# A change to a kernel

A Trainium2 kernel in raw Bass. Each change is traced through the code before it is run; then its result is given, and at the end why.

## The inputs

From the reference program:

~~~python
D_MODEL = 1024
BATCH = 1
SEQ = 512
DEPTH = 1
CHUNK = 64
Q_BLOCK = 128
N_HEADS = 8
QK_NOPE_DIM = 64
QK_ROPE_DIM = 32
V_HEAD_DIM = 64
Q_LORA_RANK = 512
KV_LORA_RANK = 256
MLA_WIDTH = N_HEADS * V_HEAD_DIM
ROPE_THETA = 10000.0
POOL_WINDOWS = (2, 4, 8, 16)
N_POOL_GROUPS = len(POOL_WINDOWS)
POOL_WIDTH = D_MODEL // 2
POOL_GROUP_DIM = POOL_WIDTH // N_POOL_GROUPS
MIX_WIDTH = MLA_WIDTH + POOL_WIDTH
IN_COLS = Q_LORA_RANK + KV_LORA_RANK + QK_ROPE_DIM + POOL_WIDTH
D_FF = 2816
LN_EPS = 1e-5
RMS_EPS = 1e-6
N_SUBLAYERS = 3
ALPHA = (2.0 * DEPTH) ** 0.25
BETA = (8.0 * DEPTH) ** -0.25
kernel_name = "hybrid_mla_multiscale_pool_macaron_deepnorm_adaln"
_drawn_inputs = setup_inputs
def setup_inputs(seed: int = 0) -> dict:
    key = jax.random.key(seed)
    ks = jax.random.split(key, 24)
    f32 = jnp.float32
    def nrm(k, shape, scale):
        return jax.random.normal(k, shape, f32) * scale
    x = jax.random.normal(ks[0], (BATCH, SEQ, D_MODEL), f32)
    c = jax.random.normal(ks[1], (BATCH, D_MODEL), f32)
    offsets = jax.random.randint(ks[2], (BATCH, 1), 0, 1024, dtype=jnp.int32)
    positions = offsets + jnp.arange(SEQ, dtype=jnp.int32)[None, :]
    return {
        'x': x,
        'c': c,
        'positions': positions,
        'ln_in_g': 1.0 + nrm(ks[3], (D_MODEL,), 0.02),
        'ln_in_b': nrm(ks[4], (D_MODEL,), 0.02),
        'w_ada': nrm(ks[5], (DEPTH, D_MODEL, N_SUBLAYERS * 3 * D_MODEL), 0.5 * D_MODEL ** -0.5),
        'b_ada': nrm(ks[6], (DEPTH, N_SUBLAYERS * 3 * D_MODEL), 0.02),
        'ffn1_w_in': nrm(ks[7], (DEPTH, D_MODEL, 2 * D_FF), D_MODEL ** -0.5),
        'ffn1_w_out': nrm(ks[8], (DEPTH, D_FF, D_MODEL), BETA * D_FF ** -0.5),
        'w_in': nrm(ks[9], (DEPTH, D_MODEL, IN_COLS), D_MODEL ** -0.5),
        'q_norm_g': 1.0 + nrm(ks[10], (DEPTH, Q_LORA_RANK), 0.02),
        'kv_norm_g': 1.0 + nrm(ks[11], (DEPTH, KV_LORA_RANK), 0.02),
        'w_uq': nrm(ks[12], (DEPTH, Q_LORA_RANK, N_HEADS * (QK_NOPE_DIM + QK_ROPE_DIM)), Q_LORA_RANK ** -0.5),
        'w_ukv': nrm(ks[13], (DEPTH, KV_LORA_RANK, N_HEADS * (QK_NOPE_DIM + V_HEAD_DIM)), KV_LORA_RANK ** -0.5),
        'pool_w': nrm(ks[14], (DEPTH, N_POOL_GROUPS, POOL_GROUP_DIM, POOL_GROUP_DIM), POOL_GROUP_DIM ** -0.5),
        'pool_b': nrm(ks[15], (DEPTH, N_POOL_GROUPS, POOL_GROUP_DIM), 0.02),
        'pool_scale': 1.0 + nrm(ks[16], (DEPTH, POOL_WIDTH), 0.02),
        'w_out': nrm(ks[17], (DEPTH, MIX_WIDTH, D_MODEL), BETA * MIX_WIDTH ** -0.5),
        'ffn2_w_in': nrm(ks[18], (DEPTH, D_MODEL, 2 * D_FF), D_MODEL ** -0.5),
        'ffn2_w_out': nrm(ks[19], (DEPTH, D_FF, D_MODEL), BETA * D_FF ** -0.5),
        'post_ln_g': 1.0 + nrm(ks[20], (DEPTH, N_SUBLAYERS, D_MODEL), 0.02),
        'post_ln_b': nrm(ks[21], (DEPTH, N_SUBLAYERS, D_MODEL), 0.02),
    }
def setup_inputs(seed=0):
    import zlib
    import numpy as np
    out = dict(_drawn_inputs(seed))
    spreads = {}
    factors = {'ln_in_g': 3.003,
     'ln_in_b': 2.864,
     'b_ada': 5.94,
     'q_norm_g': 8.0,
     'kv_norm_g': 8.0,
     'w_uq': 5.049,
     'pool_b': 8.0,
     'pool_scale': 8.0}
    for name, (base, spread) in spreads.items():
        noise = np.random.default_rng([zlib.crc32(name.encode()), seed]).standard_normal(out[name].shape)
        drawn = base * np.exp(spread * noise) if base else spread * noise
        out[name] = __import__('jax').numpy.asarray(drawn.astype(out[name].dtype))
    for name, factor in factors.items():
        out[name] = (out[name] * factor).astype(out[name].dtype)
    return out
~~~

## The kernel

This version passes the check below. Parts that the changes do not touch are left out, as marked.

~~~python
import math
from contextlib import ExitStack
import numpy as np
import concourse.bass as bass
from concourse import mybir
P = 128
TOK = 512
D = 1024
KD = D // P
D_FF = 2816
FT = D_FF // P
HEADS, NOPE, ROPE, VDIM = 8, 64, 32, 64
QR, KVR = 512, 256
KQ, KKV = QR // P, KVR // P
WINDOWS = (2, 4, 8, 16)
NPG = len(WINDOWS)
PADW = 16
CHUNK = 64
# ... lines 19 to 24 stand in the diff
LEAD = 3
# ... lines 26 to 31 stand in the diff
DOWN = DPM * KD
N_PROJ = 2 + 1 + KQ + NPG
MIX = N_PROJ + 1 + 1 + HEADS // 2 + KD
F1 = 0
F1_DOWN = F1 + UP
MX = F1_DOWN + DOWN
U_KNOPE = MX + N_PROJ
U_V = U_KNOPE + 1
U_UQ = U_V + 1
# ... lines 41 to 45 left out
C_LNG = 0
C_LNB = C_LNG + 4 * KD
C_BADA = C_LNB + 4 * KD
C_QG = C_BADA + 9 * KD
# ... lines 50 to 53 left out
C_SIGN = C_FREQ + 1
C_RCNT = C_SIGN + 1
C_ID = C_RCNT + PADW
COLS = C_ID + P
ADA = 9 * KD
# ... lines 59 to 92 left out
def split_next(base, i):
    if base != F1:
        return base + i + LEAD
    if i < SLOTS:
        return EARLY + i
    return i + LEAD if i + LEAD >= EARLY + SLOTS else None
def up_bank(f, t):
    if f == 0:
        return 2 * t if t < EARLY // 2 else 2 * ((t - EARLY // 2) % 2)
# ... lines 102 to 107 left out
def build(nc, xT, wunits, ada_w, c_rows, pos_rows, cols_dram, pool_w, outT):
    F32, F32R, BF16, I32 = (mybir.dt.float32, mybir.dt.float32r, mybir.dt.bfloat16, mybir.dt.int32)
    ALU, ACT, AX = mybir.AluOpType, mybir.ActivationFunctionType, mybir.AxisListType
    ADD, SUB, MUL = ALU.add, ALU.subtract, ALU.mult
    with ExitStack() as ctx:
        def sb(name, shape, dt=F32, where=ctx):
            return where.enter_context(nc.sbuf_tensor(name, shape, dt))
        def sem(name):
            return ctx.enter_context(nc.semaphore(name))
        cols = sb("cols", [P, COLS])
        mod = sb("mod", [P, ADA])
        modb = sb("modb", [P, ADA])
# ... lines 120 to 123 left out
        h_hi = sb("h_hi", [P, KD, TOK], F32R)
        h_lo = sb("h_lo", [P, KD, TOK], F32R)
        x = sb("x", [P, KD, TOK])
# ... lines 127 to 129 left out
        act_t = sb("act_t", [P, 2, TOK])
        s_sum = sb("s_sum", [P, TOK])
        q_sum = sb("q_sum", [P, TOK])
        sq = sb("sq", [P, 2, TOK])
        var = sb("var", [P, TOK])
        y0 = sb("y0", [P, TOK])
        tmp = sb("tmp", [P, TOK])
        rstd = sb("rstd", [P, TOK])
        shift = sb("shift", [P, TOK])
        scale1 = sb("scale1", [P, 3, KD])
        G = sb("G", [P, 3, KD])
# ... lines 141 to 148 stand in the diff
        ident = cols[:, C_ID:C_ID + P]
        def parts(n, lo, hi):
            if SLOTS <= n < EARLY:
                return w_hi_early[:, n - SLOTS, lo:hi], w_lo_early[:, n - SLOTS, lo:hi]
            return w_hi[:, w_slot(n), lo:hi], w_lo[:, w_slot(n), lo:hi]
        with ExitStack() as start:
            ada_first = sb("ada_first", [P, FIRST_RING, D], F32, start)
# ... lines 156 to 162 stand in the diff
            trstd = sb("trstd", [P, QB], F32, start)
            tshift = sb("tshift", [P, QB], F32, start)
        ffn_ctx = ExitStack()
        a_hi1 = sb("a_hi1", [P, FT, TOK], F32R, ffn_ctx)
        a_lo1 = sb("a_lo1", [P, FT, TOK], F32R, ffn_ctx)
        c_act = sb("c_act", [P, D], F32, ffn_ctx)
# ... lines 169 to 171 left out
        cqn_hi = sb("cqn_hi", [P, KQ, TOK], F32R, mix_ctx)
        cqn_lo = sb("cqn_lo", [P, KQ, TOK], F32R, mix_ctx)
        ckvn_hi = sb("ckvn_hi", [P, KKV, TOK], F32R, mix_ctx)
        ckvn_lo = sb("ckvn_lo", [P, KKV, TOK], F32R, mix_ctx)
        ckv = sb("ckv", [P, KKV, TOK], F32, mix_ctx)
        cq = sb("cq", [P, KQ, TOK], F32, mix_ctx)
        u = sb("u", [P, NPG, PADW + TOK], F32, mix_ctx)
        wsum = sb("wsum", [P, 2, PADW + TOK], F32, mix_ctx)
        Q = sb("Q", [P, HEADS, TOK], F32, mix_ctx)
        K = sb("K", [P, HEADS, TOK], F32, mix_ctx)
        V = sb("V", [P, QB, HEADS * VDIM], F32, mix_ctx)
        pt_even = sb("pt_even", [P, QB, TOK], F32, mix_ctx)
        poolw = sb("poolw", [P, NPG * P], F32, mix_ctx)
        nmax = sb("nmax", [P, HEADS * QB], F32, mix_ctx)
        psums = sb("psums", [P, HEADS * QB], F32, mix_ctx)
        pinv = sb("pinv", [P, HEADS * QB], F32, mix_ctx)
        mix_ctx.close()
        ffn_ctx = ExitStack()
        a_hi2 = sb("a_hi2", [P, FT, TOK], F32R, ffn_ctx)
        a_lo2 = sb("a_lo2", [P, FT, TOK], F32R, ffn_ctx)
        ffn_ctx.close()
        prob = cq
        PT = [pt_even[:, :, :], u[:, :, PADW:PADW + TOK]]
        kr = V[:, 1, :]
        rope_t = tmp
        pos_i = V[:, 0, :].bitcast(I32)
        ang, turns, k1, k2, r1, r2, r3 = (Q[:, j, :] for j in range(7))
        bank = [ctx.enter_context(nc.psum_tensor(f"bank{b}", [P, TOK], F32)) for b in range(8)]
        Y0, MEAN, SQR = 4, 6, 7
        s_cols, s_pos = sem("cols_loaded"), sem("pos_loaded")
        s_c, s_poolw = sem("c_loaded"), sem("poolw_loaded")
        s_x = [sem(f"x_loaded{i}") for i in range(X_LOADS)]
        s_ada1 = [sem(f"ada_first_loaded{i}") for i in range(FIRST_RING)]
        s_raw = [sem(f"raw_loaded{i}") for i in range(SLOTS)]
        s_ada = [sem(f"ada_loaded{i}") for i in range(2)]
        s_adadone = sem("ada_tiles_done")
        s_cact = sem("c_act_ready")
        s_ones, s_pad = sem("ones_ready"), sem("pad_ready")
        s_hi, s_lo = sem("w_hi_done"), sem("w_lo_done")
        s_used = sem("units_used")
# ... lines 212 to 221 stand in the diff
        s_cc = [sem(f"shift_copied{p}") for p in range(4)]
        s_xs = [sem(f"x_shifted{p}") for p in range(4)]
        s_acc = [sem(f"sums_done{p}") for p in range(4)]
        s_st = [sem(f"stats_done{p}") for p in range(4)]
        s_rq = [sem(f"root_act{p}") for p in range(4)]
        s_rv = [sem(f"root_dve{p}") for p in range(4)]
        s_nx = [sem(f"normal_steps{p}") for p in range(4)]
        s_hf = [sem(f"h_full{p}") for p in range(4)]
        s_hh = [sem(f"h_hi_done{p}") for p in range(4)]
        s_hl = [sem(f"h_lo_done{p}") for p in range(4)]
# ... lines 232 to 256 left out
        T_Q = T_V + QB
        T_PL = T_Q + HEADS
        T_END = T_PL + NPG
        BY = (["a"] * 2 + ["d"] + ["a"] * KQ + ["d"] * NPG + ["ad"] * (HEADS // 2) + ["a"] * QB
# ... lines 261 to 277 left out
        def res_done(p):
            return (s_res[p], KD) if p else (s_tfree, KD)
        def attn_steps():
            n = HEADS * QB
            for k in range(n + 6):
                yield (k, k if k < n else None, k - 1 if 0 <= k - 1 < n else None,
                       k - 3 if 0 <= k - 3 < n else None,
                       (k - 4) // QB if (k - 4) % QB == QB - 1 and 0 <= k - 4 < n else None,
                       (k - 5) // QB if (k - 5) % QB == QB - 1 and 0 <= k - 5 < n else None)
        @block.sync
        def _(sp):
            sp.dma_start(cols[:], cols_dram).then_inc(s_cols, 16)
# ... lines 290 to 293 left out
            sp.dma_start(c_act[:], c_rows).then_inc(s_c, 16)
            def unit(n):
                slot, width = n % SLOTS, unit_width(n)
                if n >= SLOTS:
                    sp.wait_ge(s_lo, n - SLOTS + 1)
                sp.dma_start(raw[:, slot, 0:width], wunits[n][:, 0:width]).then_inc(s_raw[slot], 16)
            def ada(a):
                if a >= 2:
# ... lines 302 to 315 stand in the diff
                unit(n)
            for i in range(RING_TILES - 2):
                if split_next(F1, i) is not None:
                    unit(split_next(F1, i) + SLOTS)
                ada(i + 2)
            for n in range(split_next(F1, RING_TILES - 3) + SLOTS + 1, MX + SLOTS + LEAD):
                unit(n)
            sp.wait_ge(s_adadone, ADA)
# ... lines 324 to 326 left out
            for n in range(MX + SLOTS + LEAD, UNITS):
                unit(n)
            for m in range(KD):
                sp.wait_ge(s_hh[3], m + 1)
# ... lines 331 to 333 left out
        def _(pe):
            mm = nc.tensor.matmul
            def mm3(out, lhs, rhs, first, last):
                (lh, ll), (rh, rl) = lhs, rhs
                mm(out, lh, rh, start=first, stop=False)
                mm(out, lh, rl, start=False, stop=False)
                return mm(out, ll, rh, start=False, stop=last)
            def w(n, col):
                return parts(n, col, col + P)
            def h(k):
                return h_hi[:, k, :], h_lo[:, k, :]
            def first_units(base, p):
                for j in range(3):
                    pe.wait_ge(s_lo, base + j + 1)
                for k in range(KD):
                    pe.wait_ge(s_hh[p], k + 1)
                    for j in range(3):
                        wh, wl = w(base + j, k * P)
                        mm(bank[j][:], wh, h_hi[:, k, :], start=k == 0, stop=False)
                        mm(bank[j][:], wl, h_hi[:, k, :], start=False, stop=False)
                    pe.wait_ge(s_hl[p], k + 1)
                    for j in range(3):
                        wh, _ = w(base + j, k * P)
                        last = mm(bank[j][:], wh, h_lo[:, k, :], start=False, stop=k == KD - 1)
                        if k == KD - 1:
                            last.then_inc(s_used, 1)
            def whole_unit(n, out):
                for k in range(KD):
                    last = mm3(out, w(n, k * P), h(k), k == 0, k == KD - 1)
                last.then_inc(s_used, 1)
            def up(base, f, t, halves=range(2)):
                for j in halves:
                    n = base + 2 * t + j
                    pe.wait_ge(s_lo, n + 1)
                    if j == 0 and t >= 2:
                        pe.wait_ge(s_prod[f], t - 2 if f == 0 and t < EARLY // 2 + 2 else t - 1)
                    whole_unit(n, bank[up_bank(f, t) + j][:])
            def transpose_x(k):
                if k >= 2:
                    pe.wait_ge(s_tfree, k - 1)
                for t in range(QB):
                    last = nc.tensor.transpose(bank[6 + k % 2][:, t * P:(t + 1) * P],
                                               x_tok[:, t, k * P:(k + 1) * P], ident)
                last.then_inc(s_tp, 1)
            def early_units():
                pe.wait_ge(s_cols, 16)
                for k in range(KD):
                    if k % (KD // X_LOADS) == 0:
                        pe.wait_ge(s_x[k * X_LOADS // KD], 16)
                    for t in range(QB):
                        last = nc.tensor.transpose(bank[2 * t + k // 4][:, k % 4 * P:(k % 4 + 1) * P],
                                                   x[:, k, t * P:(t + 1) * P], ident)
# ... lines 386 to 395 stand in the diff
                            mm3(bank[k][:], w(k, kk * P), h(kk), kk == 0, False)
                    pe.wait_ge(s_hh[0], k + 1)
                    for j in range(min(k + 1, EARLY)):
# ... lines 399 to 412 stand in the diff
                mm(bank[MEAN][:], ones_t[:], x[:, 0, :], start=True, stop=True).then_inc(s_cm[p], 1)
            def stats_begin(p):
                pe.wait_ge(s_acc[p], 2 * (KD - 2))
                mm(bank[MEAN][:], ones_d[:], s_sum[:], start=True, stop=False)
                mm(bank[SQR][:], ones_d[:], q_sum[:], start=True, stop=False)
            def stats_end(p):
                pe.wait_ge(s_e[p], KD)
                mm(bank[MEAN][:], ones_d[:], x[:, KD - 1, :], start=False, stop=True).then_inc(s_st[p], 1)
                pe.wait_ge(s_sq[p], KD)
                mm(bank[SQR][:], ones_d[:], sq[:, (KD - 1) % 2, :], start=False, stop=True)\
                    .then_inc(s_st[p], 1)
            def down_tile(base, per, p, rhs, k_last, m, ready):
                y = bank[Y0 + m % 2][:]
                for j in range(per):
# ... lines 427 to 430 left out
                    for kk in range(k_last if j == per - 1 else KD):
# ... lines 432 to 438 left out
                        last = mm3(y, w(n, kk * P), rhs(k), k == 0,
                                   j == per - 1 and kk == k_last - 1)
                    last.then_inc(s_used, 1)
# ... lines 442 to 445 left out
            def ffn(base, f, p, a_hi, a_lo):
                if f == 0:
                    early_units()
                    for t in range(EARLY // 2, FT):
# ... lines 450 to 463 left out
            for t in range(3, N_PROJ):
# ... lines 465 to 468 left out
                if t == 4:
                    pe.wait_ge(s_msum, 1)
                    mm(bank[MEAN][:], ones_t[:], s_sum[:], start=True, stop=True).then_inc(s_mst, 1)
                if t == 7:
                    pe.wait_ge(s_msum, KQ)
                    mm(bank[SQR][:], ones_t[:], q_sum[:], start=True, stop=True).then_inc(s_mst, 1)
            pe.wait_ge(s_lo, U_KNOPE + 1)
            pe.wait_ge(s_ll, KKV)
            for j in range(HEADS // 2):
                t = T_KN + j
                emptied(pe, t - 4)
                for k in range(KKV):
                    last = mm3(bank[t % 4][:], w(U_KNOPE, (k * 4 + j) * P),
                               (ckvn_hi[:, k, :], ckvn_lo[:, k, :]), k == 0, k == KKV - 1)
                last.then_inc(s_used if j == HEADS // 2 - 1 else s_grp, 1)
            pe.wait_ge(s_lo, U_V + 1)
            for j in range(QB):
                t = T_V + j
                emptied(pe, t - 4)
                for k in range(KKV):
                    c0 = k * HEADS * VDIM
                    last = mm3(bank[t % 4][:],
# ... lines 491 to 493 left out
                last.then_inc(s_used if j == QB - 1 else s_grp, 1)
            for hd in range(HEADS):
# ... lines 496 to 499 left out
                for k in range(KQ):
                    last = mm3(bank[t % 4][:], w(U_UQ + hd // 2, (hd % 2 * KQ + k) * P),
                               (cqn_hi[:, k, :], cqn_lo[:, k, :]), k == 0, k == KQ - 1)
                last.then_inc(s_used if hd % 2 else s_grp, 1)
# ... lines 504 to 512 left out
            for step, k, _, kt, hv, _ in attn_steps():
# ... lines 514 to 520 left out
                if kt is not None:
# ... lines 522 to 528 left out
                    for j in range(i + 1):
                        last = nc.tensor.transpose(out[:, j * P:(j + 1) * P],
                                                   prob[:, kt % 3, j * P:(j + 1) * P], ident)
                    last.then_inc(s_t, 1)
                if hv is not None:
                    pe.wait_ge(s_te, QB * (hv + 1))
# ... lines 535 to 537 left out
                    for j in range(QB):
                        last = mm(bank[hv // 2 % 2][r0:r0 + VDIM, j * P:],
                                  V[:, j, hv * VDIM:(hv + 1) * VDIM], PT[hv % 2][:, j, j * P:],
                                  start=j == 0, stop=j == QB - 1)
                    last.then_inc(s_pv, 1)
# ... lines 543 to 545 left out
        def act_hi(act, n):
            slot, width = n % SLOTS, unit_width(n)
            act.wait_ge(s_raw[slot], 16 * (n // SLOTS + 1))
            if n >= EARLY:
                act.wait_ge(s_used, w_before(n))
            nc.scalar.activation(parts(n, 0, width)[0], raw[:, slot, 0:width], ACT.Copy)\
                .then_inc(s_hi, 1)
        def dve_lo(dve, n):
# ... lines 554 to 556 left out
            nc.vector.tensor_tensor(lo, raw[:, slot, 0:width], hi.bitcast(F32), SUB).then_inc(s_lo, 1)
        @block.scalar
        def _(act):
            fn = nc.scalar.activation
            def root(p, mean_at):
                act.wait_ge(s_st[p], mean_at)
                fn(tmp[:], bank[MEAN][:], ACT.Square).then_inc(s_rq[p], 1)
                act.wait_ge(s_rv[p], 1)
                fn(y0[:], var[:], ACT.Ln).then_inc(s_rq[p], 1)
                act.wait_ge(s_rq[p], 2)
                fn(y0[:], y0[:], ACT.Exp, scale=-0.5).then_inc(s_rq[p], 1)
            def preload(n, func):
                act.wait_ge(s_ones, 3)
                fn(unused[:, n:n + 1], halfpi[:], func)
            def h_split(p):
                for m in range(KD):
                    act.wait_ge(s_hf[p], m + 1)
                    fn(h_hi[:, m, :], act_t[:, m % 2, :], ACT.Copy).then_inc(s_hh[p], 1)
            def square(p, m):
                if m == 0:
                    return
                if m == 1:
                    act.wait_ge(s_xs[p], 1)
                    fn(q_sum[:], x[:, 0, :], ACT.Square).then_inc(s_sq[p], 1)
# ... lines 581 to 583 left out
                fn(sq[:, m % 2, :], x[:, m, :], ACT.Square).then_inc(s_sq[p], 1)
            def up(base, f, a_hi):
                for t in range(FT + 1):
                    if t < FT and split_next(base, 2 * t) is not None:
                        act_hi(act, split_next(base, 2 * t))
                    if t >= 1:
                        act.wait_ge(s_prod[f], t)
                        fn(a_hi[:, t - 1, :], act_t[:, (t - 1) % 2, :], ACT.Copy).then_inc(s_ah[f], 1)
                    if t < FT:
# ... lines 593 to 595 left out
                        fn(act_t[:, t % 2, :], bank[up_bank(f, t)][:], ACT.Silu).then_inc(s_silu[f], 1)
                        if split_next(base, 2 * t + 1) is not None:
                            act_hi(act, split_next(base, 2 * t + 1))
            def ffn(base, f, p, a_hi):
                up(base, f, a_hi)
                for m in range(KD):
                    for j in range(DPM):
                        n = base + UP + DPM * m + j + LEAD
                        if j == DPM - 1 and m < KD - 1:
                            square(p, m)
                        if n < UNITS:
                            act_hi(act, n)
                preload(2 + f, ACT.Ln)
                square(p, KD - 1)
# ... lines 610 to 636 stand in the diff
                act.wait_ge(s_used, MX + t + 1)
                fn(dst, bank[t % 4][:], ACT.Copy)
                fn(sq_dst, bank[t % 4][:], ACT.Square).then_inc(s_eva, 1)
                act_hi(act, MX + t + LEAD)
            def rms_root(which):
                act.wait_ge(s_mv, 4 * which + 1)
                fn(y0[:], var[:], ACT.Ln).then_inc(s_ma, 1)
                act.wait_ge(s_ma, 2 * which + 1)
                fn(y0[:], y0[:], ACT.Exp, scale=-0.5).then_inc(s_ma, 1)
            latent(0, ckv[:, 0, :], s_sum[:])
            latent(1, ckv[:, 1, :], sq[:, 0, :])
            act_hi(act, MX + 2 + LEAD)
# ... lines 649 to 653 left out
            for j in range(KKV):
                act.wait_ge(s_full, j + 1)
                fn(ckvn_hi[:, j, :], ckv[:, j, :], ACT.Copy).then_inc(s_lh, 1)
            act.wait_ge(s_msum, 2)
            latent(6, cq[:, 3, :], sq[:, 1, :])
            act_hi(act, MX + 7 + LEAD)
            rms_root(1)
            for j in range(KQ):
                act.wait_ge(s_full, KKV + j + 1)
                fn(cqn_hi[:, j, :], cq[:, j, :], ACT.Copy).then_inc(s_lh, 1)
            act_hi(act, MX + 8 + LEAD)
            act_hi(act, MX + 9 + LEAD)
            act_hi(act, MX + 10 + LEAD)
            for j in range(HEADS // 2):
                t = T_KN + j
                group_ready(act, t)
                fn(K[0:NOPE, 2 * j, :], bank[t % 4][0:NOPE, :], ACT.Copy).then_inc(s_eva, 1)
            act_hi(act, U_KNOPE + LEAD)
            act.wait_ge(s_rope, ROPE_STEPS)
            fn(rope_t[64:96, :], r1[64:96, :], ACT.Abs).then_inc(s_ropet, 1)
            act.wait_ge(s_ropet, 1)
            act.wait_ge(s_cols, 16)
            fn(rope_t[64:96, :], rope_t[64:96, :], ACT.Sin, scale=-1.0,
               bias=halfpi[64:96, :]).then_inc(s_ropet, 1)
            fn(rope_t[96:128, :], r1[96:128, :], ACT.Sin,
               scale=cols[96:128, C_SIGN:C_SIGN + 1]).then_inc(s_ropet, 1)
            for j in range(QB):
# ... lines 681 to 684 left out
                fn(V[:, j, :], bank[t % 4][:], ACT.Copy).then_inc(s_eva, 1)
# ... lines 686 to 688 left out
            for hd in range(HEADS):
                t = T_Q + hd
                group_ready(act, t)
                fn(Q[0:NOPE, hd, :], bank[t % 4][0:NOPE, :], ACT.Copy).then_inc(s_eva, 1)
                if hd % 2:
                    act_hi(act, U_UQ + hd // 2 + LEAD)
            for g in range(NPG):
                act.wait_ge(s_evd, sum("d" in b for b in BY[:T_PL + g + 1]))
                fn(h_hi[:, HEADS // 2 + g, :], act_t[:, g % 2, :], ACT.Copy).then_inc(s_ph, 1)
            for step, k, _, kt, _, hm in attn_steps():
                if k is not None:
# ... lines 700 to 703 left out
                    fn(prob[:, k % 3, 0:(i + 1) * P], bank[4 + k % 3][:, 0:(i + 1) * P], ACT.Exp,
                       bias=nmax[:, k:k + 1], accum_out=psums[:, k:k + 1]).then_inc(s_exp, 1)
                if kt is not None:
# ... lines 707 to 710 left out
                    fn(PT[hd % 2][:, 0:i + 1, i * P:(i + 1) * P],
                       bank[7 if kt % 2 == 0 else 3][:, 0:(i + 1) * P]
                       .rearrange("p (j n) -> p j n", n=P), ACT.Copy).then_inc(s_te, 1)
                if hm is not None:
                    act.wait_ge(s_pv, hm + 1)
                    r0 = VDIM * (hm % 2)
                    fn(h_hi[r0:r0 + VDIM, hm // 2, :], bank[hm // 2 % 2][r0:r0 + VDIM, :],
                       ACT.Copy).then_inc(s_mh, 1)
            for m in range(KD):
                act_hi(act, U_OUT + m + LEAD)
# ... lines 721 to 727 left out
            for m in range(KD):
                act.wait_ge(s_nx[3], 2 * m + 2)
                fn(x[:, m, :], x[:, m, :], ACT.Identity, scale=cols[:, C_LNG + 3 * KD + m:C_LNG + 3 * KD + m + 1],
                   bias=cols[:, C_LNB + 3 * KD + m:C_LNB + 3 * KD + m + 1]).then_inc(s_hh[3], 1)
        @block.vector
        def _(dve):
            tt, ts, stt, cp = (nc.vector.tensor_tensor, nc.vector.tensor_scalar,
                               nc.vector.scalar_tensor_tensor, nc.vector.tensor_copy)
            junk_ring = var[:].bitcast(BF16)
            junks = [var[:].bitcast(BF16), tmp[:].bitcast(BF16)]
            def ada(slot_ap, loaded, t, prev_done, junk=junk_ring):
                dve.wait_ge(*loaded)
                if prev_done is not None:
                    dve.wait_ge(s_adadone, prev_done)
                stt(junk, slot_ap, 1.0, c_act[:], MUL, MUL, accum_out=mod[:, t:t + 1])\
                    .then_inc(s_adadone, 1)
            def ada_ring_tile(a):
                ada(ada_ring[:, a % 2, :], (s_ada[a % 2], 16 * (a // 2 + 1)), ADA_FIRST + a, ADA_FIRST + a)
            ncol = [0]
            def col(ins):
                ins.then_inc(s_col, 1)
                ncol[0] += 1
                dve.wait_ge(s_col, ncol[0])
            def c8(c):
                return cols[:, c:c + KD]
            def add_bias(a, b):
                col(tt(modb[:, a:b], mod[:, a:b], cols[:, C_BADA + a:C_BADA + b], ADD))
            def derive_in(s):
                sh, sc = 3 * KD * s, 3 * KD * s + KD
                add_bias(sh, sh + 2 * KD)
                col(ts(scale1[:, s, :], modb[:, sc:sc + KD], 1.0, None, ADD))
# ... lines 759 to 774 stand in the diff
                stt(tmp[:], tmp[:], -0.5, var[:], MUL, MUL).then_inc(s_rv[p], 1)
                dve.wait_ge(s_rv[p], 3)
                stt(rstd[:], tmp[:], 1.5, y0[:], ADD, MUL).then_inc(s_rv[p], 1)
                dve.wait_ge(s_rv[p], 4)
                stt(shift[:], bank[MEAN][:], -1.0, rstd[:], MUL, MUL).then_inc(s_rv[p], 1)
            def h_full(p, m):
                dve.wait_ge(s_nx[p], 2 * m + 2)
                if m >= 2:
                    dve.wait_ge(s_hl[p], m - 1)
                ts(act_t[:, m % 2, :], x[:, m, :], G[:, p, m:m + 1], B[:, p, m:m + 1], MUL, ADD)\
                    .then_inc(s_hf[p], 1)
            def normalise(p, h_too=True):
                dve.wait_ge(s_rv[p], 4)
                def a(m):
                    tt(x[:, m, :], x[:, m, :], rstd[:], MUL).then_inc(s_nx[p], 1)
                def b(m):
                    if m == 0:
                        dve.wait_ge(s_rv[p], 5)
                    dve.wait_ge(s_nx[p], 2 * m + 1)
                    tt(x[:, m, :], x[:, m, :], shift[:], ADD).then_inc(s_nx[p], 1)
# ... lines 795 to 801 left out
            def residual(p, m, ready_at):
# ... lines 803 to 810 left out
                stt(x[:, m, :], bank[Y0 + m % 2][:], gate[:, p - 1, m:m + 1], x[:, m, :], MUL, ADD)\
                    .then_inc(s_e[p], 1)
            def product(base, f, t):
                dve.wait_ge(s_silu[f], t + 1)
                dve.wait_ge(s_used, base + 2 * t + 2)
                tt(act_t[:, t % 2, :], act_t[:, t % 2, :], bank[up_bank(f, t) + 1][:], MUL)\
                    .then_inc(s_prod[f], 1)
            def ffn(base, f, p):
# ... lines 819 to 827 left out
                if f == 0:
                    dve.wait_ge(s_adadone, ADA_FIRST + 2 * FT)
# ... lines 830 to 832 left out
                for m in range(KD):
# ... lines 834 to 841 left out
                            ada_ring_tile(a)
                    if f == 0 and m == KD - 3:
                        dve.wait_ge(s_adadone, ADA)
                        derive_in(2)
                        derive_gate(2)
# ... lines 847 to 860 stand in the diff
                nroot[0] += 1
                dve.wait_ge(s_tv, nroot[0])
            rt(ts(tvar[:], meanvar[:, :, 1], LN_EPS, None, ADD))
            rt(ts(ttmp[:].bitcast(I32), tvar[:].bitcast(I32), 1, None, ALU.logical_shift_right))
            rt(ts(trstd[:].bitcast(I32), ttmp[:].bitcast(I32), -1.0, float(ROOT_MAGIC), MUL, ADD))
            for i in range(ROOT_NEWTON):
                rt(tt(ttmp[:], trstd[:], trstd[:], MUL))
                rt(stt(ttmp[:], ttmp[:], -0.5, tvar[:], MUL, MUL))
# ... lines 869 to 886 stand in the diff
            def lo_after(n):
                dve_lo(dve, n + LEAD)
            def rms_newton(which, src, scale):
                dve.wait_ge(s_mst, which + 1)
                b = 4 * which
                ts(var[:], src, scale, RMS_EPS, MUL, ADD).then_inc(s_mv, 1)
                dve.wait_ge(s_ma, 2 * which + 2)
                tt(tmp[:], y0[:], y0[:], MUL).then_inc(s_mv, 1)
                dve.wait_ge(s_mv, b + 2)
                stt(tmp[:], tmp[:], -0.5, var[:], MUL, MUL).then_inc(s_mv, 1)
                dve.wait_ge(s_mv, b + 3)
                stt(rstd[:], tmp[:], 1.5, y0[:], ADD, MUL).then_inc(s_mv, 1)
# ... lines 899 to 907 left out
            def nearest(dst, src, scale):
                rp(ts(dst, src, scale, MAGIC, MUL, ADD))
                rp(ts(dst, dst, -MAGIC, None, ADD))
            def reduce_angle(r):
                nearest(turns, r, 1.0 / (2.0 * math.pi))
                for part in TWO_PI_PARTS:
                    rp(stt(r, turns, -part, r, MUL, ADD))
            def rope_angles():
                dve.wait_ge(s_pos, 16)
                rp(cp(ang, pos_i))
                rp(ts(ang, ang, cols[:, C_FREQ:C_FREQ + 1], None, MUL))
                nearest(k1, ang, 2.0 ** -12)
                rp(stt(r1, k1, -2.0 ** 12, ang, MUL, ADD))
                nearest(k2, k1, 2.0 ** -10)
                rp(stt(k1, k2, -2.0 ** 10, k1, MUL, ADD))
            def rope_high_parts():
                rp(ts(r2, k1, PI12_PARTS[0], None, MUL))
                reduce_angle(r2)
                rp(stt(r2, k1, PI12_PARTS[1], r2, MUL, ADD))
                rp(ts(r3, k2, PI22_PARTS[0], None, MUL))
                reduce_angle(r3)
                rp(stt(r3, k2, PI22_PARTS[1], r3, MUL, ADD))
            def rope_sum():
                rp(tt(r1, r1, r2, ADD))
                rp(tt(r1, r1, r3, ADD))
# ... lines 933 to 956 left out
            for j in range(KQ):
                stt(cq[:, j, :], cq[:, j, :], qg[:, j:j + 1], rstd[:], MUL, MUL).then_inc(s_full, 1)
# ... lines 959 to 970 left out
            tt(kr[64:128, :], kr[64:128, :], rope_t[64:128, :], MUL).then_inc(s_krp, 1)
            dve.wait_ge(s_krp, 1)
            cp(act_t[64:96, 0, :], kr[96:128, :]).then_inc(s_krp, 1)
            dve.wait_ge(s_krp, 2)
            tt(act_t[64:96, 1, :], act_t[64:96, 0, :], kr[64:96, :], ADD).then_inc(s_krp, 1)
            lo_after(U_V)
            for hd in range(HEADS):
# ... lines 978 to 984 left out
                tt(Q[64:96, hd, :], b[64:96, :], rope_t[64:96, :], MUL).then_inc(s_qp, 1)
                tt(act_t[64:96, hd % 2, :], b[96:128, :], rope_t[96:128, :], MUL).then_inc(s_evd, 1)
                if hd % 2:
                    lo_after(U_UQ + hd // 2)
            for g in range(NPG):
# ... lines 990 to 995 left out
                ts(act_t[:, g % 2, :], bank[t % 4][:], cols[:, C_PB + g:C_PB + g + 1],
                   cols[:, C_PS + g:C_PS + g + 1], ADD, MUL).then_inc(s_evd, 1)
            for step, k, kn, _, _, hm in attn_steps():
                if k is not None:
                    i = k % QB
# ... lines 1001 to 1006 left out
                if kn is not None:
                    i = kn % QB
# ... lines 1009 to 1012 left out
                    ts(pr, pr, pinv[:, kn:kn + 1], None, MUL).then_inc(s_p, 1)
                if hm is not None:
                    dve.wait_ge(s_mh, hm + 1)
                    r0 = VDIM * (hm % 2)
                    tt(h_lo[r0:r0 + VDIM, hm // 2, :], bank[hm // 2 % 2][r0:r0 + VDIM, :],
                       h_hi[r0:r0 + VDIM, hm // 2, :].bitcast(F32), SUB).then_inc(s_ml, 1)
            for m in range(KD):
                lo_after(U_OUT + m)
                residual(2, m, U_OUT + m + 1)
            root(2, 2)
            normalise(2)
            ffn(F2, 1, 3)
# ... lines 1025 to 1043 stand in the diff
                    .then_inc(s_hl[p], 1)
            def h_split(p):
# ... lines 1046 to 1052 stand in the diff
                tt(a_lo[:, t, :], act_t[:, t % 2, :], a_hi[:, t, :].bitcast(F32), SUB)\
                    .then_inc(s_al[f], 1)
            def sums(p):
                pool.wait_ge(s_cc[p], 1)
                pool.wait_ge(*res_done(p - 1))
                for m in range(KD):
                    tt(x[:, m, :], x[:, m, :], shift[:], SUB).then_inc(s_xs[p], 1)
                for m in range(1, KD - 1):
                    pool.wait_ge(s_e[p], m + 1)
                    if m == 1:
                        pool.wait_ge(s_xs[p], 1)
                        tt(s_sum[:], x[:, 0, :], x[:, 1, :], ADD).then_inc(s_acc[p], 1)
                    else:
                        pool.wait_ge(s_acc[p], 2 * m - 2)
                        tt(s_sum[:], s_sum[:], x[:, m, :], ADD).then_inc(s_acc[p], 1)
                    pool.wait_ge(s_sq[p], m + 1)
                    tt(q_sum[:], q_sum[:], sq[:, m % 2, :], ADD).then_inc(s_acc[p], 1)
            def ffn(f, p, a_hi, a_lo):
                for t in range(FT):
                    a_split(f, a_hi, a_lo, t)
                sums(p)
            nc.gpsimd.memset(ones_t[:], 1.0 / P).then_inc(s_ones, 1)
# ... lines 1075 to 1085 stand in the diff
            nc.gpsimd.memset(u[:, :, 0:PADW], 0.0).then_inc(s_pad, 1)
            pool.wait_ge(s_eva, 2)
            tt(s_sum[:], s_sum[:], sq[:, 0, :], ADD).then_inc(s_msum, 1)
            pool.wait_ge(s_eva, 4)
            tt(q_sum[:], q_sum[:], sq[:, 1, :], ADD).then_inc(s_msum, 1)
            for j in range(KKV):
                pool.wait_ge(s_lh, j + 1)
                tt(ckvn_lo[:, j, :], ckv[:, j, :], ckvn_hi[:, j, :].bitcast(F32), SUB)\
                    .then_inc(s_ll, 1)
            for j in (2, 3):
                pool.wait_ge(s_eva, 3 + j)
                pool.wait_ge(s_msum, j)
                tt(q_sum[:], q_sum[:], sq[:, j % 2, :], ADD).then_inc(s_msum, 1)
# ... lines 1099 to 1103 left out
            def windows(g):
                pool.wait_ge(s_pad, 1)
                pool.wait_ge(s_evd, 2 + g)
                src, end = u[:, g, :], PADW + TOK
                for d in range(g + 1):
                    s, dst = 1 << d, wsum[:, d % 2, :]
                    win(tt(dst[:, 2 * s - 1:end], src[:, 2 * s - 1:end], src[:, s - 1:end - s], ADD))
                    src = dst
                wn, mean = WINDOWS[g], wsum[:, (g + 1) % 2, :]
                win(ts(mean[:, PADW:], src[:, PADW:], 1.0 / wn, 0.0, MUL, ADD))
                win(tt(mean[:, PADW:PADW + wn], src[:, PADW:PADW + wn],
                       cols[:, C_RCNT:C_RCNT + wn], MUL))
                win(tt(u[:, g, PADW:], mean[:, PADW:], u[:, g, PADW:], SUB))
                assert nwin[0] == POOLED[g]
            windows(0)
            for j in range(KQ):
                pool.wait_ge(s_lh, KKV + j + 1)
                tt(cqn_lo[:, j, :], cq[:, j, :], cqn_hi[:, j, :].bitcast(F32), SUB).then_inc(s_ll, 1)
            for g in range(1, NPG):
                windows(g)
            for hd in range(HEADS):
                pool.wait_ge(s_evd, sum("d" in b for b in BY[:T_Q + hd + 1]))
                tt(Q[64:96, hd, :], Q[64:96, hd, :], act_t[64:96, hd % 2, :], ADD).then_inc(s_q, 1)
            for g in range(NPG):
                pool.wait_ge(s_ph, g + 1)
                tt(h_lo[:, HEADS // 2 + g, :], act_t[:, g % 2, :],
                   h_hi[:, HEADS // 2 + g, :].bitcast(F32), SUB).then_inc(s_pl, 1)
# ... lines 1131 to 1133 left out
def kernel(**inputs):
# ... lines 1135 to 1170 left out
    cols = np.concatenate([
# ... lines 1172 to 1191 left out
~~~

## The check

Each version is built for the chip and then run in the instruction-level simulator with its race detector on. The run must end, and the outputs must be finite and agree with the reference within bounds. A version can fail by a data race, a semaphore race, a deadlock, NaN or inf, wrong values, a read of memory that it has not written, or a refusal by the build. The simulator fills memory that was never written with NaN and refuses most reads of bytes that still belong to an earlier tile.

## Change 1, to the kernel above

~~~diff
--- before.py
+++ after.py
@@ -19,6 +19,7 @@
 QB = TOK // P
 ALPHA = 2.0 ** 0.25
 LN_EPS, RMS_EPS = 1e-5, 1e-6
+SUM_EPS = LN_EPS / ALPHA ** 2
 SM_SCALE = (NOPE + ROPE) ** -0.5
 MASKED = -3.0e38
 SLOTS = 4
@@ -26,6 +27,7 @@
 EARLY = 6
 FIRST_RING = 12
 X_LOADS = 4
+BN_PARTS = 2
 UNIT = KD * P
 UP = 2 * FT
 DPM = 3
@@ -141,8 +143,9 @@
         B0 = scale1
         B = sb("B", [P, 3, KD])
         gate = sb("gate", [P, 3, KD])
-        ag = sb("ag", [P, 3, KD])
-        ab = sb("ab", [P, 3, KD])
+        mod_pair = sb("mod_pair", [P, KD, 2])
+        bias_pair = sb("bias_pair", [P, KD, 2])
+        first_col = sb("first_col", [P, KD, 2])
         ones_t = sb("ones_t", [P, P])
         ones_d = sb("ones_d", [P, P])
         margin = sb("margin", [P, 16])
@@ -156,7 +159,7 @@
             x_tok = sb("x_tok", [P, QB, D], F32, start)
             w_hi_early = sb("w_hi_early", [P, EARLY - SLOTS, UNIT], F32R, start)
             w_lo_early = sb("w_lo_early", [P, EARLY - SLOTS, UNIT], F32R, start)
-            bn6 = sb("bn6", [P, QB, 2, 6], F32, start)
+            bn6 = sb("bn6", [P, QB, BN_PARTS, 6], F32, start)
             meanvar = sb("meanvar", [P, QB, 2], F32, start)
             tvar = sb("tvar", [P, QB], F32, start)
             ttmp = sb("ttmp", [P, QB], F32, start)
@@ -212,10 +215,10 @@
         s_col = sem("derived_columns")
         s_out = sem("out_stored")
         s_bn, s_tv = sem("x_stats"), sem("x_root")
-        s_xna, s_xnd = sem("x_normal_act"), sem("x_normal_dve")
+        s_xna = sem("x_normal")
         s_tok = sem("x_token_major")
         s_tp, s_tfree = sem("x_transposed"), sem("x_copied")
-        s_fc, s_agb = sem("first_columns"), sem("residual_columns")
+        s_fc, s_bp = sem("first_columns"), sem("bias_pairs")
         s_e = [sem(f"e_done{p}") for p in range(4)]
         s_sq = [sem(f"sq_done{p}") for p in range(4)]
         s_cm = [sem(f"tile0_mean{p}") for p in range(4)]
@@ -302,14 +305,14 @@
                     sp.wait_ge(s_adadone, ADA_FIRST + a - 1)
                 sp.dma_start(ada_ring[:, a % 2, :], ada_w[ADA_FIRST + a]).then_inc(s_ada[a % 2], 16)
             for k in range(KD):
+                if k < EARLY:
+                    unit(k)
                 for i, t in enumerate((KD + k, k)):
                     a = 2 * k + i
                     if a >= FIRST_RING:
                         sp.wait_ge(s_adadone, a - FIRST_RING + 1)
                     sp.dma_start(ada_first[:, a % FIRST_RING, :], ada_w[t])\
                         .then_inc(s_ada1[a % FIRST_RING], 16)
-                if k < EARLY:
-                    unit(k)
             for a in range(2):
                 ada(a)
             for n in range(EARLY, EARLY + SLOTS):
@@ -386,10 +389,13 @@
                         if k % 4 == 3:
                             last.then_inc(s_tok, 1)
                 pe.wait_ge(s_xna, QB)
-                pe.wait_ge(s_xnd, QB)
-                transpose_x(0)
-                transpose_x(1)
+                for k in range(KD // 2):
+                    transpose_x(k)
                 for k in range(KD - 1):
+                    if k:
+                        pe.wait_ge(s_hl[0], k)
+                        for j in range(min(k, EARLY)):
+                            mm(bank[j][:], w(j, (k - 1) * P)[0], h_lo[:, k - 1, :], start=False, stop=False)
                     if k < EARLY:
                         pe.wait_ge(s_lo, k + 1)
                         for kk in range(k):
@@ -399,14 +405,13 @@
                         wh, wl = w(j, k * P)
                         mm(bank[j][:], wh, h_hi[:, k, :], start=k == 0, stop=False)
                         mm(bank[j][:], wl, h_hi[:, k, :], start=False, stop=False)
-                    if k + 2 < KD:
-                        transpose_x(k + 2)
-                    pe.wait_ge(s_hl[0], k + 1)
-                    for j in range(min(k + 1, EARLY)):
-                        mm(bank[j][:], w(j, k * P)[0], h_lo[:, k, :], start=False, stop=False)
-                pe.wait_ge(s_hh[0], KD)
+                    if k < KD // 2:
+                        if k == 0:
+                            pe.wait_ge(s_xna, 2 * QB)
+                        transpose_x(k + KD // 2)
                 pe.wait_ge(s_hl[0], KD)
                 for j in range(EARLY):
+                    mm(bank[j][:], w(j, (KD - 2) * P)[0], h_lo[:, KD - 2, :], start=False, stop=False)
                     mm3(bank[j][:], w(j, (KD - 1) * P), h(KD - 1), False, True).then_inc(s_used, 1)
             def shift_mean(p):
                 pe.wait_ge(s_e[p], 1)
@@ -610,27 +615,35 @@
                 root(p, 1)
             act.wait_ge(s_c, 16)
             fn(c_act[:], c_act[:], ACT.Silu).then_inc(s_cact, 1)
+            act_hi(act, 0)
+            def normal(t, i):
+                fn(x_tok[:, t, i * TOK:(i + 1) * TOK], bank[2 * t + i][:], ACT.Identity,
+                   scale=trstd[:, t:t + 1], bias=tshift[:, t:t + 1]).then_inc(s_xna, 1)
+            def affine(k):
+                act.wait_ge(s_tp, k + 1)
+                fn(x[:, k, :], bank[6 + k % 2][:], ACT.Identity, scale=cols[:, C_LNG + k:C_LNG + k + 1],
+                   bias=cols[:, C_LNB + k:C_LNB + k + 1]).then_inc(s_tfree, 1)
             act.wait_ge(s_tv, ROOT_STEPS)
-            for t in (0, 2):
-                for i in range(2):
-                    fn(x_tok[:, t, i * TOK:(i + 1) * TOK], bank[2 * t + i][:], ACT.Identity,
-                       scale=trstd[:, t:t + 1], bias=tshift[:, t:t + 1]).then_inc(s_xna, 1)
-            act_hi(act, 0)
+            for t in range(QB):
+                normal(t, 0)
+            affine(0)
+            affine(1)
             for k in range(KD):
-                b = bank[6 + k % 2]
-                act.wait_ge(s_tp, k + 1)
-                act.wait_ge(s_fc, 4 * k + 4)
+                act.wait_ge(s_fc, k + 1)
+                act.wait_ge(s_tfree, k + 1)
                 if k >= 2:
                     act.wait_ge(s_hl[0], k - 1)
-                fn(act_t[:, k % 2, :], b[:], ACT.Identity, scale=G[:, 0, k:k + 1],
-                   bias=B[:, 0, k:k + 1]).then_inc(s_hf[0], 1)
+                fn(act_t[:, k % 2, :], x[:, k, :], ACT.Identity, scale=first_col[:, k, 0:1],
+                   bias=first_col[:, k, 1:2]).then_inc(s_hf[0], 1)
                 act.wait_ge(s_hf[0], k + 1)
                 fn(h_hi[:, k, :], act_t[:, k % 2, :], ACT.Copy).then_inc(s_hh[0], 1)
-                act.wait_ge(s_agb, 2)
-                fn(x[:, k, :], b[:], ACT.Identity, scale=ag[:, 0, k:k + 1],
-                   bias=ab[:, 0, k:k + 1]).then_inc(s_tfree, 1)
                 if k + 1 < EARLY:
                     act_hi(act, k + 1)
+                if k < 2:
+                    normal(2 * k, 1)
+                    normal(2 * k + 1, 1)
+                if k + 2 < KD:
+                    affine(k + 2)
             ffn(F1, 0, 1, a_hi1)
             h_split(1)
             def latent(t, dst, sq_dst):
@@ -759,16 +772,14 @@
                 col(tt(G[:, s, :], scale1[:, s, :], c8(C_LNG + s * KD), MUL))
                 col(tt(B0[:, s, :], scale1[:, s, :], c8(C_LNB + s * KD), MUL))
                 col(tt(B[:, s, :], B0[:, s, :], modb[:, sh:sh + KD], ADD))
-                col(ts(ag[:, s, :], c8(C_LNG + s * KD), ALPHA, None, MUL))
-                col(ts(ab[:, s, :], c8(C_LNB + s * KD), ALPHA, None, MUL))
             def derive_gate(s):
                 g = 3 * KD * s + 2 * KD
                 add_bias(g, g + KD)
-                col(ts(gate[:, s, :], modb[:, g:g + KD], 1.0 if s == 1 else 0.5, None, MUL))
+                col(ts(gate[:, s, :], modb[:, g:g + KD], (1.0 if s == 1 else 0.5) / ALPHA, None, MUL))
             def root(p, both_at):
                 dve.wait_ge(s_st[p], both_at)
                 dve.wait_ge(s_rq[p], 1)
-                stt(var[:], bank[SQR][:], LN_EPS, tmp[:], ADD, SUB).then_inc(s_rv[p], 1)
+                stt(var[:], bank[SQR][:], SUM_EPS, tmp[:], ADD, SUB).then_inc(s_rv[p], 1)
                 dve.wait_ge(s_rq[p], 3)
                 tt(tmp[:], y0[:], y0[:], MUL).then_inc(s_rv[p], 1)
                 dve.wait_ge(s_rv[p], 2)
@@ -847,14 +858,14 @@
                 residual(p, KD - 1, base + UP + DPM * KD)
                 root(p, 2)
                 normalise(p, h_too=p < 3)
-            for i in range(2):
+            for i in range(BN_PARTS):
                 for t in range(QB):
                     dve.wait_ge(s_tok, QB * i + t + 1)
                     nc.vector.bn_stats(bn6[:, t, i, :], bank[2 * t + i][:]).then_inc(s_bn, 1)
             for t in range(QB):
-                dve.wait_ge(s_bn, QB + t + 1)
+                dve.wait_ge(s_bn, (BN_PARTS - 1) * QB + t + 1)
                 nc.vector.bn_aggr(meanvar[:, t, :], bn6[:, t, :, :]).then_inc(s_bn, 1)
-            dve.wait_ge(s_bn, 3 * QB)
+            dve.wait_ge(s_bn, (BN_PARTS + 1) * QB)
             nroot = [0]
             def rt(ins):
                 ins.then_inc(s_tv, 1)
@@ -869,18 +880,26 @@
                 rt(stt(trstd[:], ttmp[:], 1.5, trstd[:], ADD, MUL))
             rt(stt(tshift[:], meanvar[:, :, 0], -1.0, trstd[:], MUL, MUL))
             assert nroot[0] == ROOT_STEPS
-            for t in (1, 3):
+            dve.wait_ge(s_cact, 1)
+            def first_low(k):
+                dve.wait_ge(s_hh[0], k + 1)
+                tt(h_lo[:, k, :], act_t[:, k % 2, :], h_hi[:, k, :].bitcast(F32), SUB).then_inc(s_hl[0], 1)
+            dve.wait_ge(s_bp, 2)
+            for k in range(KD):
                 for i in range(2):
-                    ts(x_tok[:, t, i * TOK:(i + 1) * TOK], bank[2 * t + i][:], trstd[:, t:t + 1],
-                       tshift[:, t:t + 1], MUL, ADD).then_inc(s_xnd, 1)
-            dve.wait_ge(s_cact, 1)
-            for k in range(KD):
-                for i, t in enumerate((KD + k, k)):
                     a = 2 * k + i
-                    ada(ada_first[:, a % FIRST_RING, :], (s_ada1[a % FIRST_RING], 16 * (a // FIRST_RING + 1)),
-                        t, a - 1 if a >= 2 else None, junks[a % 2])
+                    dve.wait_ge(s_ada1[a % FIRST_RING], 16 * (a // FIRST_RING + 1))
+                    if a >= 2:
+                        dve.wait_ge(s_adadone, a - 1)
+                    stt(junks[a % 2], ada_first[:, a % FIRST_RING, :], 1.0, c_act[:], MUL, MUL,
+                        accum_out=mod_pair[:, k, i:i + 1]).then_inc(s_adadone, 1)
+                dve.wait_ge(s_adadone, 2 * k + 2)
+                tt(first_col[:, k, :], mod_pair[:, k, :], bias_pair[:, k, :], ADD).then_inc(s_fc, 1)
                 if k < EARLY:
                     dve_lo(dve, k)
+                if k:
+                    first_low(k - 1)
+            first_low(KD - 1)
             dve.wait_ge(s_cols, 16)
             col(ts(qg[:], cols[:, C_QG:C_QG + KQ], SM_SCALE, None, MUL))
             ffn(F1, 0, 1)
@@ -1025,19 +1044,6 @@
         @block.gpsimd
         def _(pool):
             tt, ts = nc.gpsimd.tensor_tensor, nc.gpsimd.tensor_scalar
-            def first_columns(k):
-                c0, done = 4 * k, s_fc
-                sc, sh = KD + k, k
-                pool.wait_ge(s_adadone, 2 * k + 2)
-                ts(scale1[:, 0, k:k + 1], mod[:, sc:sc + 1], 1.0, cols[:, C_BADA + sc:C_BADA + sc + 1],
-                    ADD, ADD).then_inc(done, 1)
-                tt(modb[:, sh:sh + 1], mod[:, sh:sh + 1], cols[:, C_BADA + sh:C_BADA + sh + 1], ADD)\
-                    .then_inc(done, 1)
-                pool.wait_ge(done, c0 + 2)
-                tt(G[:, 0, k:k + 1], scale1[:, 0, k:k + 1], cols[:, C_LNG + k:C_LNG + k + 1], MUL)\
-                    .then_inc(done, 1)
-                ts(B[:, 0, k:k + 1], scale1[:, 0, k:k + 1], cols[:, C_LNB + k:C_LNB + k + 1],
-                    modb[:, sh:sh + 1], MUL, ADD).then_inc(done, 1)
             def h_low(p, m):
                 pool.wait_ge(s_hh[p], m + 1)
                 tt(h_lo[:, m, :], act_t[:, m % 2, :], h_hi[:, m, :].bitcast(F32), SUB)\
@@ -1046,7 +1052,9 @@
                 for m in range(KD):
                     h_low(p, m)
                 for m in range(KD):
-                    ts(x[:, m, :], x[:, m, :], ag[:, p, m:m + 1], ab[:, p, m:m + 1], MUL, ADD)\
+                    c = p * KD + m
+                    ts(x[:, m, :], x[:, m, :], cols[:, C_LNG + c:C_LNG + c + 1],
+                       cols[:, C_LNB + c:C_LNB + c + 1], MUL, ADD)\
                         .then_inc(s_res[p], 1)
             def a_split(f, a_hi, a_lo, t):
                 pool.wait_ge(s_ah[f], t + 1)
@@ -1075,11 +1083,8 @@
             nc.gpsimd.memset(ones_d[:], 1.0 / D).then_inc(s_ones, 1)
             nc.gpsimd.memset(halfpi[:], math.pi / 2).then_inc(s_ones, 1)
             pool.wait_ge(s_cols, 16)
-            ts(ag[:, 0, :], cols[:, C_LNG:C_LNG + KD], ALPHA, 0.0, MUL, ADD).then_inc(s_agb, 1)
-            ts(ab[:, 0, :], cols[:, C_LNB:C_LNB + KD], ALPHA, 0.0, MUL, ADD).then_inc(s_agb, 1)
-            for k in range(KD):
-                first_columns(k)
-                h_low(0, k)
+            ts(bias_pair[:, :, 0], cols[:, C_BADA + KD:C_BADA + 2 * KD], 1.0, 0.0, ADD, ADD).then_inc(s_bp, 1)
+            ts(bias_pair[:, :, 1], cols[:, C_BADA:C_BADA + KD], 1.0, 0.0, MUL, ADD).then_inc(s_bp, 1)
             ffn(0, 1, a_hi1, a_lo1)
             h_split(1)
             pool.wait_ge(s_hl[1], KD)
~~~

### Trace

1. The hunks, in the diff's order.
   - Constants: `SUM_EPS` and `BN_PARTS = 2`.
   - Columns: `ag`, `ab` give way to `mod_pair`, `bias_pair`, `first_col`, each `[P, KD, 2]`. `bn6` keeps its shape.
   - Semaphores: `s_xnd` goes, `s_agb` becomes `s_bp`, `s_xna` counts more.
   - SP: `unit(k)` moves ahead of two `ada_first` loads.
   - PE `early_units`: four `transpose_x` up front, four inside the loop, low products one step later. Banks 0 to 7.
   - ACT: `normal`, `affine`, new loop order, on `x_tok`, `x`, `act_t`, `h_hi`, banks 0 to 7.
   - DVE: gate over ALPHA, `SUM_EPS`, bn counts, `first_low`, column pairs.
   - Pool: `first_columns` and `h_low(0, k)` go, `h_split` scales by `cols`, two `bias_pair` writes come in.

2. Does removing ALPHA keep the algebra? Before, the sum was ALPHA·x + gate·y. Now it is x + (gate/ALPHA)·y, smaller by ALPHA. The variance shrinks by ALPHA², and `SUM_EPS = LN_EPS / ALPHA ** 2` shrinks with it, so the normalised value is equal. `h_split(p)` applies `C_LNG + p*KD`, the same gains without ALPHA. The final ACT pass already uses `C_LNG + 3 * KD` on a normalised x. The algebra holds.

3. First columns. For a = 2k the loaded tile is t = KD+k (scale), for a = 2k+1 it is t = k (shift). `bias_pair[:, :, 0]` is b_ada of KD..2KD, plus 1.0 plus 0.0, and entry 1 is b_ada of 0..KD. `first_col` is therefore (1+scale, shift), and act_t = x·(1+scale)+shift with x already affine. Old G·n + B expands to the same. `mod_pair` is read after `s_adadone >= 2k+2`, and `bias_pair` after `s_bp >= 2`. `mod[:, 0:16]` is no longer written. `derive_gate(0)` starts at column 2·KD = 16, and `derive_in(1)` at 24. Which calls stand in `ffn` is partly left out, but no printed line reads columns 0 to 15 for s = 0.

4. SP and DVE progress. `unit(4)` waits for `s_lo >= 1`, now ahead of ada tiles 8 and 9. DVE reaches `dve_lo(0)` after tiles 0 and 1, both issued earlier, and `act_hi(0)` precedes the ACT loop. `unit(5)` needs `s_lo >= 2`, which needs tiles 2 and 3 and `act_hi(1)` at the end of ACT trip 0. ACT trip 0 needs `s_fc >= 1` only. Tile 12 waits for `s_adadone >= 1`. No cycle forms.

5. `act_t` reuse: ACT at k = 2 waits for `s_hl[0] >= 1`, which is `first_low(0)`, the reader of slot 0. At k = 7 it waits for 6, `first_low(5)`, the reader of slot 1. `first_low(k)` waits for `s_hh[0] >= k+1`, which follows the `act_t` write through `s_hf[0]`. Closed.

6. PE product coverage. At k = 1 the low product of 0 goes to bank 0 after `s_hl[0] >= 1`. The catch-up for unit 1 does `mm3` with h(0), then the two high products. At k = 6 the low product of 5 goes to banks 0 to 5. The tail adds the low product of 6 and the full `mm3` of 7. Each unit gets each of its three terms once.

7. Which bank does each normalisation read? The first transposes write `bank[2 * t + k // 4]`, so token block t, half i, lies in bank 2t+i:
   - half 0: banks 0, 2, 4, 6
   - half 1: banks 1, 3, 5, 7

   `normal(t, i)` reads `bank[2 * t + i][:]`, so `normal(3, 1)` reads bank 7.

8. Which bank does `transpose_x(k)` write? It writes `bank[6 + k % 2]`: k = 0 and 2 to bank 6, k = 1 and 3 to bank 7. PE now waits only for `pe.wait_ge(s_xna, QB)`, value 4, reached by `normal(0..3, 0)`. That frees banks 0, 2, 4 and 6, and it makes the `x_tok` columns 0 to 511 for k = 0..3 valid. Bank 6 is safe. Bank 7 has been read by `bn_stats` but not by `normal(3, 1)`.

9. Could another wait hold back `transpose_x(1)`? For k = 1 the `if k >= 2` test skips the `s_tfree` wait. The wait for `2 * QB` comes later, inside `if k == 0`, before `transpose_x(4)`. The removed `pe.wait_ge(s_xnd, QB)`, with the former `s_xna` count, used to cover bank 7. Nothing does now.

10. The ACT order is `normal(0..3, 0)`, `affine(0)`, `affine(1)`, then trip 0 with `normal(0, 1)`, `normal(1, 1)`, `affine(2)`, then trip 1 with `normal(2, 1)`, `normal(3, 1)`, `affine(3)`. `affine(1)` waits for `s_tp >= 2`, so `transpose_x(1)` has overwritten bank 7 before `normal(3, 1)` reads it, on every schedule. The token block 3 half 1 values are lost.

11. Is every bank 7 access ordered, so that this is only a wrong value? `transpose_x(3)` waits for `s_tfree >= 2`, that is `affine(1)`. It signals `s_tp` 4. Before `normal(3, 1)` ACT has waited for `s_tp >= 3` in `affine(2)` only, and the wait for 4 is in `affine(3)`, after it. The other waits in trips 0 and 1 are on `s_fc`, `s_tfree`, `s_hf[0]` and the raw loads of `act_hi`. DVE in those trips waits on loads and ACT, never on PE after `s_tp` 3. PE in turn waits for nothing from `normal(3, 1)` before `transpose_x(3)`. The PE write and the ACT read of bank 7 are thus unordered. The Trainium skill's PSUM page says engines on one bank and quadrant must be guarded by a semaphore, and that the hardware does not arbitrate.

12. Remaining banks. Bank 1 is first written by products at k = 1, behind `s_xna >= 8`, and banks 3 and 5 come later still. Only bank 7 is exposed. Does the run get past there? ACT trip 1 needs `s_fc >= 2` and no PE step beyond `s_tp` 3, so `s_xna` reaches 8 and PE goes on. There is no hang.

13. Weighing. The wrong contents of bank 7 are certain, but they would show only in the comparison at the end. The unordered pair `transpose_x(3)` write against `normal(3, 1)` read is met earlier, with the race detector on. The forecast is a data race on PSUM bank 7, with wrong values behind it.

Verdict before the run: it fails with a data race (chance of passing: 3 in 100).

### Result

The version failed with a data race.

~~~text
PsumBankConflict: PSUM bank conflict (core 0): Activation READ(bank7) and the earlier PE WRITE(bank7) both use PSUM bank 7, partitions 0-31, and nothing orders them: the earlier instruction is PE instruction #48 and engine Activation is only synchronized with PE instructions through #44.
Prior Instruction I-585 :  PE Matmult out=[dt.float32@bank7_set+384:[[512, 128], [1, 128]]] in=[dt.float32@cols_set+168:[[296, 128], [1, 128]], dt.float32@x_tok_set+3456:[[4096, 128], [1, 128]]] start_tensor_calc=True stop_tensor_calc=True is_transpose=True tile_size=(128, 128) tile_position=(0, 0)  update:S[x_transposed]++1
Current Instruction I-5065 : ACT Activation out=[dt.float32@x_tok_set+3584:[[4096, 128], [1, 512]]] in=[dt.float32@bank7_set:[[512, 128], [1, 512]], dt.float32@tshift_set+3:[[4, 128], [1, 1]], dt.float32@trstd_set+3:[[4, 128], [1, 1]], 0] func=ActivationFunctionType.Identity  update:S[x_normal]++1
~~~

## Trying a fix

Step 11 names it: PE #48 ends `transpose_x(3)` (x_tok 3456 = 3·1024 + 384), I-5065 is `normal(3, 1)`, and #44 ends `transpose_x(2)`. By step 10 `transpose_x(1)` also destroys bank 7, so `normal(3, 1)` must come before every x transpose, counted in PE's first wait.

~~~diff
--- before.py
+++ after.py
@@ -389,5 +389,5 @@
                         if k % 4 == 3:
                             last.then_inc(s_tok, 1)
-                pe.wait_ge(s_xna, QB)
+                pe.wait_ge(s_xna, QB + 1)
                 for k in range(KD // 2):
                     transpose_x(k)
@@ -627,4 +627,5 @@
             for t in range(QB):
                 normal(t, 0)
+            normal(QB - 1, 1)
             affine(0)
             affine(1)
@@ -642,5 +643,6 @@
                 if k < 2:
                     normal(2 * k, 1)
-                    normal(2 * k + 1, 1)
+                    if k == 0:
+                        normal(2 * k + 1, 1)
                 if k + 2 < KD:
                     affine(k + 2)
~~~

The fifth `s_xna` increment is now `normal(3, 1)`, and PE waits for 5 before writing bank 6 or 7. Banks 1, 3 and 5 stay behind the wait for 8, still reached in ACT trip 1 with no need of `transpose_x(4)`. The total stays 8, and no tensor is added. What remains is a second fault in left-out lines or in the moved scaling, which the first race could have hidden. Chance of passing: 88 in 100.

The patched version passed the check.

The run confirms that the patched version passes the whole check; it was not run on a chip. The patch cures the fault and keeps the two-phase normalisation, except that `normal(3, 1)` now precedes `affine(0)`. "Before every x transpose" and "before writing bank 6 or 7" are too wide: `transpose_x(0)` writes bank 6 and needs only four counts, and the first transposes fill both banks before that wait. No other place needs mending.

## Why change 1 failed

The deciding rule is in the message and on the Trainium skill's PSUM page: two engines on one bank and quadrant must be ordered by a semaphore. Before the change, `pe.wait_ge(s_xnd, QB)` stood ahead of `transpose_x(0)` and covered bank 7, since DVE then normalised blocks 1 and 3, both halves.

On a chip. The certain overwrite by `transpose_x(1)` alone would do harm; this was not run.

The trace in hindsight. The forecast was right. Step 11 decided it, naming the exact pair and the last wait, `s_tp >= 3`.

Step 4 is false in "ACT trip 0 needs `s_fc >= 1` only": it also waits on `s_tfree`, `s_hf[0]`, the raw load in `act_hi(1)` and, in `affine(2)`, `s_tp >= 3`. It is also false in `act_hi(1)` "at the end of ACT trip 0", since two `normal` calls and `affine(2)` follow.

Step 9 is false in "with the former `s_xna` count, used to cover bank 7": ACT then read t = 0 and 2, banks 0, 1, 4 and 5, so `s_xnd` alone covered it.

Step 12 is false in "ACT trip 1 needs `s_fc >= 2` and no PE step beyond `s_tp` 3": that holds only up to `normal(3, 1)`, since `affine(3)` at the end of trip 1 waits for `s_tp >= 4`. `s_xna` still reaches 8 before that wait.

Step 3 rests partly on left-out `ffn` lines; the pass of the patched version bears out its values. The wrong values of step 10 were never shown by a run, since the race stopped the failing version; the patched version removes them by reading bank 7 before any `transpose_x`.

To carry over. When a change splits the evacuation of several banks into two phases and lets their next writer start after the first phase, list which banks the first wait really frees and compare them with every bank that writer touches before the wait for the second phase.
